# A change to a kernel

A Trainium2 kernel in Tile. Each change is traced through the code before it is run; then its result is given, and at the end why.

## The inputs

From the reference program:

~~~python
D_MODEL = 2048
BATCH = 1
SEQ = 256
DEPTH = 1
SSM_WIDTH = D_MODEL // 2
SSM_GROUP = 16
SSM_GROUPS = SSM_WIDTH // SSM_GROUP
SSM_STATE = 64
DT_MIN = 0.001
DT_MAX = 0.1
ATTN_HEADS = 8
HEAD_DIM = 128
ATTN_WIDTH = ATTN_HEADS * HEAD_DIM
MOBA_BLOCK = 256
MOBA_TOPK = 3
Q_BLOCK = 128
REL_BUCKETS = 32
REL_MAX_DIST = 128
D_FF = 4 * D_MODEL
N_MOD = 6
EPS = 1e-6
NEG_INF = -1e30
IN_WIDTH = SSM_WIDTH + 3 * ATTN_WIDTH + 2 * D_MODEL
kernel_name = "hybrid_s5_moba_gated_block"
_drawn_inputs = setup_inputs
def setup_inputs(seed: int = 0) -> dict:
    key = jax.random.key(seed)
    ks = jax.random.split(key, 24)
    f32 = jnp.float32
    nrm = lambda k, shape, s: jax.random.normal(k, shape, f32) * s
    n_idx = jnp.arange(SSM_STATE, dtype=f32)
    a_re = -0.5 + nrm(ks[4], (DEPTH, SSM_GROUPS, SSM_STATE), 0.01)
    a_im = math.pi * n_idx + nrm(ks[5], (DEPTH, SSM_GROUPS, SSM_STATE), 0.01)
    log_dt = jax.random.uniform(ks[6], (DEPTH, SSM_GROUPS), f32,
                                math.log(DT_MIN), math.log(DT_MAX))
    return {
        "x": nrm(ks[0], (BATCH, SEQ, D_MODEL), 1.0),
        "c": nrm(ks[1], (BATCH, D_MODEL), 1.0),
        "rel_bias": nrm(ks[2], (REL_BUCKETS, ATTN_HEADS), 0.5),
        "w_ada": nrm(ks[3], (DEPTH, D_MODEL, N_MOD * D_MODEL), 0.5 * D_MODEL ** -0.5),
        "b_ada": nrm(ks[7], (DEPTH, N_MOD * D_MODEL), 0.02),
        "norm_mix_g": 1.0 + nrm(ks[8], (DEPTH, D_MODEL), 0.02),
        "w_in": nrm(ks[9], (DEPTH, D_MODEL, IN_WIDTH), D_MODEL ** -0.5),
        "ssm_a_re": a_re,
        "ssm_a_im": a_im,
        "ssm_log_dt": log_dt,
        "ssm_b_re": nrm(ks[10], (DEPTH, SSM_GROUPS, SSM_STATE, SSM_GROUP), (2 * SSM_GROUP) ** -0.5),
        "ssm_b_im": nrm(ks[11], (DEPTH, SSM_GROUPS, SSM_STATE, SSM_GROUP), (2 * SSM_GROUP) ** -0.5),
        "ssm_c_re": nrm(ks[12], (DEPTH, SSM_GROUPS, SSM_GROUP, SSM_STATE), (2 * SSM_STATE) ** -0.5),
        "ssm_c_im": nrm(ks[13], (DEPTH, SSM_GROUPS, SSM_GROUP, SSM_STATE), (2 * SSM_STATE) ** -0.5),
        "ssm_d": nrm(ks[14], (DEPTH, SSM_WIDTH), 1.0),
        "w_glu": nrm(ks[15], (DEPTH, SSM_WIDTH, SSM_WIDTH), SSM_WIDTH ** -0.5),
        "b_glu": nrm(ks[16], (DEPTH, SSM_WIDTH), 0.02),
        "w_proj_ssm": nrm(ks[17], (DEPTH, SSM_WIDTH, D_MODEL), SSM_WIDTH ** -0.5),
        "w_proj_attn": nrm(ks[18], (DEPTH, ATTN_WIDTH, D_MODEL), ATTN_WIDTH ** -0.5),
        "w_out": nrm(ks[19], (DEPTH, D_MODEL, D_MODEL), D_MODEL ** -0.5),
        "norm_mlp_g": 1.0 + nrm(ks[20], (DEPTH, D_MODEL), 0.02),
        "w_ff1": nrm(ks[21], (DEPTH, D_MODEL, D_FF), D_MODEL ** -0.5),
        "w_ff2": nrm(ks[22], (DEPTH, D_FF, D_MODEL), D_FF ** -0.5),
        "norm_final_g": 1.0 + nrm(ks[23], (D_MODEL,), 0.02),
    }
def setup_inputs(seed=0):
    import zlib
    import numpy as np
    out = dict(_drawn_inputs(seed))
    spreads = {}
    factors = {'rel_bias': 3.412,
     'norm_mix_g': 8.0,
     'ssm_a_re': 64.0,
     'ssm_a_im': 64.0,
     'ssm_log_dt': 64.0,
     'ssm_b_re': 64.0,
     'ssm_b_im': 64.0,
     'ssm_c_re': 64.0,
     'ssm_c_im': 64.0,
     'w_glu': 2.732,
     'b_glu': 64.0,
     'norm_mlp_g': 6.184,
     'norm_final_g': 8.323}
    for name, (base, spread) in spreads.items():
        noise = np.random.default_rng([zlib.crc32(name.encode()), seed]).standard_normal(out[name].shape)
        drawn = base * np.exp(spread * noise) if base else spread * noise
        out[name] = __import__('jax').numpy.asarray(drawn.astype(out[name].dtype))
    for name, factor in factors.items():
        out[name] = (out[name] * factor).astype(out[name].dtype)
    return out
~~~

## The kernel

This version passes the check below. Parts that the changes do not touch are left out, as marked.

~~~python
import math
from contextlib import ExitStack
import numpy as np
import concourse.bacc as bacc
import concourse.bass as bass
import concourse.tile as tile
from concourse import mybir
from concourse.bass_utils import run_bass_kernel_spmd as _run
from concourse.masks import make_identity
F32 = mybir.dt.float32
F32R = mybir.dt.float32r
I32 = mybir.dt.int32
AF = mybir.ActivationFunctionType
OP = mybir.AluOpType
AX = mybir.AxisListType
P = 128
S = 256
D = 2048
KT = D // P
DFF = 8192
H = 8
# ... lines 22 to 34 left out
VL = 383
# ... lines 36 to 43 left out
class Kern:
    def __init__(self, ctx, tc, a, out):
# ... lines 46 to 48 left out
        self.big = e(tc.tile_pool(name="big", bufs=1))
        self.wp = e(tc.tile_pool(name="wp", bufs=3))
        self.ps = e(tc.tile_pool(name="ps", bufs=1, space=bass.MemoryType.PSUM))
        self.dr = e(tc.tile_pool(name="dr", bufs=1, space=bass.MemoryType.DRAM))
        self.bg = []
        self.credit = 0.0
        self.rate = 0.0
    def bank(self, name):
        return self.ps.tile([P, 512], F32, name=name, tag="mm", bufs=5)
    def aux(self, name):
        return self.ps.tile([P, 512], F32, name=name, tag="ax", bufs=3)
# ... lines 60 to 66 stand in the diff
    def flush(self):
        while self.bg:
            self.bg.pop(0)()
    def load(self, src, kt, c0):
        w = self.wp.tile([P, 2, 1024], F32, name="wraw", tag="wraw", bufs=3)
        self.nc.sync.dma_start(w, src[kt * P:(kt + 2) * P, c0:c0 + 1024].rearrange("(k p) c -> p k c", p=P))
        return w
    def split(self, hi, lo, src):
        self.nc.scalar.copy(hi, src)
        self.nc.vector.tensor_sub(lo, src, hi.bitcast(F32))
    def stream(self, src, kts, c0):
        for kt in kts[::2]:
            w = self.load(src, kt, c0)
            for k in range(2):
                hi = self.wp.tile([P, 1024], F32R, name="whi", tag="whi", bufs=3)
                lo = self.wp.tile([P, 1024], F32R, name="wlo", tag="wlo", bufs=3)
# ... lines 83 to 94 stand in the diff
                st, sp = i == 0 and blk % 2 == 0, i == n - 1
                nc.tensor.matmul(o, hi[:, c], xh[:, kx, :], start=st, stop=False, skip_group_check=True)
                nc.tensor.matmul(o, hi[:, c], xl[:, kx, :], start=False, stop=False, skip_group_check=True)
                nc.tensor.matmul(o, lo[:, c], xh[:, kx, :], start=False, stop=sp, skip_group_check=True)
        return banks
    def gemm_n(self, src, kts, c0, xh, xl, koff=0):
        nc = self.nc
        banks = [self.bank(f"pn{b}") for b in range(4)]
        n = len(kts)
        for i, (kt, hi, lo) in enumerate(self.stream(src, kts, c0)):
            kx = kt - koff
            for t in range(2):
                tk = slice(t * P, (t + 1) * P)
                for s in range(2):
                    o = banks[t * 2 + s]
                    c = slice(s * 512, (s + 1) * 512)
                    st, sp = i == 0, i == n - 1
                    nc.tensor.matmul(o, xh[:, kx, tk], hi[:, c], start=st, stop=False)
                    nc.tensor.matmul(o, xl[:, kx, tk], hi[:, c], start=False, stop=False)
                    nc.tensor.matmul(o, xh[:, kx, tk], lo[:, c], start=False, stop=sp)
        return banks
    def ada_start(self, col):
        acc = self.big.tile([P, 1024], F32, name="acc", tag="acc", bufs=2)
        self.nc.gpsimd.memset(acc, 0.0)
        self.nc.gpsimd.dma_start(acc[0:1, :], self.a["b_ada"][0:1, col:col + 1024])
        return acc
    def ada_unit(self, acc, col, kt):
        w = self.load(self.w_ada, kt, col)
        for k in range(2):
            self.nc.vector.scalar_tensor_tensor(acc, w[:, k, :], self.cact[:, kt + k:kt + k + 1], acc,
                                                op0=OP.mult, op1=OP.add)
    def ada_cols(self, acc, dst):
        nc = self.nc
        p = self.aux("adac")
        for i in range(8):
            nc.tensor.matmul(p[:, i:i + 1], acc[:, i * P:(i + 1) * P], self.ones[:, 0:1], start=True, stop=True)
        nc.vector.tensor_copy(dst, p[:, 0:8])
    def ada_bcast(self, acc, dst):
        nc = self.nc
        for i in range(2):
            p = self.aux("adab")
            nc.tensor.matmul(p, self.ones, acc[:, i * 512:(i + 1) * 512], start=True, stop=True)
            nc.scalar.copy(dst[:, i * 512:(i + 1) * 512], p)
    def ada_job(self, vec, half, done):
        col = vec * D + half * 1024
        st = {}
        def unit(kt):
            if kt == 0:
                st["acc"] = self.ada_start(col)
            self.ada_unit(st["acc"], col, kt)
            if kt == KT - 2:
                done(st["acc"])
        return [lambda kt=kt: unit(kt) for kt in range(0, KT, 2)]
    def col(self, name, n):
        return self.cp.tile([P, n], F32, name=name, tag=name)
    def consts(self):
        nc, a = self.nc, self.a
        self.ident = self.col("ident", P)
        make_identity(nc, self.ident)
# ... lines 154 to 156 left out
        nc.gpsimd.memset(self.eps, EPS)
        self.mpos = self.col("mpos", 1)
        nc.gpsimd.memset(self.mpos, MAGIC)
        self.mneg = self.col("mneg", 1)
# ... lines 161 to 166 stand in the diff
        r1 = self.big.tile([P, P], F32, name="rows1", tag="SW")
        q = nc.gpsimd
        q.dma_start(r1[0:16, :], a["c"].rearrange("o (r k) -> (o r) k", k=P))
        q.dma_start(r1[16:32, :], a["norm_mix_g"].rearrange("o (r k) -> (o r) k", k=P))
# ... lines 171 to 176 left out
        nc.tensor.transpose(p[:, 0:72], r1[0:72, :], self.ident[0:72, 0:72])
# ... lines 178 to 182 left out
        self.gmlp = self.cols[:, 32:48]
        self.bglu = self.cols[:, 48:56]
        self.d2 = self.cols[:, 56:72]
    def load_x(self):
        x = self.slot("X16", [P, 2, D], name="x")
# ... lines 188 to 190 left out
    def rstd(self, ss, n, name):
# ... lines 192 to 195 left out
        nc.vector.tensor_scalar(v, ss, 1.0 / D, EPS, op0=OP.mult, op1=OP.add)
# ... lines 197 to 200 left out
        nc.vector.tensor_scalar(t, t, -0.5, 1.5, op0=OP.mult, op1=OP.add)
        nc.vector.tensor_mul(s, s, t)
        return s
    def bias_prep(self):
        nc, a = self.nc, self.a
        oh = self.slot("S3", [32, VL], name="oh")
# ... lines 207 to 211 left out
        vec = self.slot("S5", [H, VL], name="bvec")
# ... lines 213 to 216 left out
    def bias_load(self):
        self.tz = self.slot("T", [P, H, S], name="tz")
        s = self.scr
        src = bass.AP(tensor=s.tensor, offset=s.offset + 127, ap=[[VL - 1, P], [P * VL, H], [1, S]])
        self.nc.gpsimd.dma_start(self.tz, src)
    def exp_acc(self, x, name):
# ... lines 223 to 226 left out
        v.tensor_scalar(xc, x, 170.0, -170.0, op0=OP.min, op1=OP.max)
        v.tensor_scalar(nn, xc, LOG2E, MAGIC, op0=OP.mult, op1=OP.add)
        v.tensor_scalar(nn, nn, MAGIC, None, op0=OP.subtract)
        v.scalar_tensor_tensor(r, nn, -LN2H, xc, op0=OP.mult, op1=OP.add)
        v.scalar_tensor_tensor(r, nn, -LN2L, r, op0=OP.mult, op1=OP.add)
        v.tensor_scalar(q, r, 1.0 / 5040, None, op0=OP.mult)
        for k in (720, 120, 24, 6, 2, 1):
            v.scalar_tensor_tensor(q, q, 1.0 / k, r, op0=OP.add, op1=OP.mult)
        v.tensor_scalar(n1, nn, 0.5, MAGIC, op0=OP.mult, op1=OP.add)
# ... lines 236 to 242 left out
    def ssm_params(self):
# ... lines 244 to 253 left out
        nc.tensor.transpose(p[:, 0:96], r2[0:96, :], self.ident[0:96, 0:96])
        par = self.col("par", 96)
        v.tensor_copy(par, p[:, 0:96])
        are, aim, ldt = par[:, 0:32], par[:, 32:64], par[:, 64:96]
        qq, s1, s2, _ = self.exp_acc(ldt, "dt")
        dt = self.col("dt", 32)
        v.scalar_tensor_tensor(dt, qq, 1.0, s1, op0=OP.add, op1=OP.mult)
# ... lines 261 to 267 left out
        v.scalar_tensor_tensor(mag, qq, 1.0, s1, op0=OP.add, op1=OP.mult)
# ... lines 269 to 271 left out
        v.scalar_tensor_tensor(em1, ss, -1.0, em1, op0=OP.add, op1=OP.add)
        n = self.col("tn", 32)
        r = self.col("tr", 32)
        v.tensor_scalar(n, th, INV2PI, MAGIC, op0=OP.mult, op1=OP.add)
        v.tensor_scalar(n, n, MAGIC, None, op0=OP.subtract)
        v.scalar_tensor_tensor(r, n, -PI1, th, op0=OP.mult, op1=OP.add)
        v.scalar_tensor_tensor(r, n, -PI2, r, op0=OP.mult, op1=OP.add)
        v.scalar_tensor_tensor(r, n, -PI3, r, op0=OP.mult, op1=OP.add)
        v.tensor_scalar(r, r, 3.141592, -3.141592, op0=OP.min, op1=OP.max)
        self.g = self.col("g", 32)
        v.tensor_scalar(self.g, r, 2.0 * INV2PI, None, op0=OP.mult)
        v.tensor_scalar(n, self.g, MAGIC, MAGIC, op0=OP.add, op1=OP.subtract)
        v.tensor_sub(self.g, self.g, n)
        sh, sn = self.col("sh", 32), self.col("sn", 32)
        nc.scalar.activation(sh, r, AF.Sin, scale=0.5)
        nc.scalar.activation(sn, r, AF.Sin)
        v.tensor_mul(sh, sh, sh)
        v.scalar_tensor_tensor(sh, sh, -2.0, mag, op0=OP.mult, op1=OP.mult)
        AB = self.col("AB", 128)
        A = AB.rearrange("p (c k j) -> p c k j", c=2, k=2)
        self.Are, self.Aim = A[:, 0], A[:, 1]
        v.tensor_add(A[:, 0, 0], mag, sh)
        v.tensor_mul(A[:, 1, 0], mag, sn)
# ... lines 295 to 301 left out
        v.scalar_tensor_tensor(A[:, 1, 1], A[:, 0, 0], 2.0, A[:, 1, 0], op0=OP.mult, op1=OP.mult)
# ... lines 303 to 315 left out
        v.tensor_mul(t, pre, aim)
        v.tensor_sub(fi, fi, t)
        v.tensor_mul(fi, fi, den)
# ... lines 319 to 350 stand in the diff
            v.tensor_mul(t2, xi, bc(ai))
            v.tensor_sub(orr, t1, t2)
            v.tensor_mul(t1, xi, bc(ar))
            v.tensor_mul(t2, xr, bc(ai))
# ... lines 355 to 361 stand in the diff
            o = slice(h * 16, (h + 1) * 16)
# ... lines 363 to 368 stand in the diff
                p = self.aux("trv")
# ... lines 370 to 380 stand in the diff
        v.tensor_mul(u2, c4(ci), ab4(self.Aim))
# ... lines 382 to 400 stand in the diff
            for k in range(4):
                t = 4 * b + k
# ... lines 403 to 426 stand in the diff
            p = self.aux("trh")
            for k in range(2):
                for t in range(2):
                    nc.tensor.transpose(p[:, k * S + t * P:k * S + (t + 1) * P],
                                        x[:, t, (kt + k) * P:(kt + k + 1) * P], self.ident)
            h = self.big.tile([P, 2, S], F32, name="htmp", tag="htmp", bufs=1)
            for k in range(2):
                nc.scalar.activation(h[:, k, :], p[:, k * S:(k + 1) * S], AF.Identity,
                                     scale=A[:, kt + k:kt + k + 1], bias=B[:, kt + k:kt + k + 1])
            self.split(self.ah[:, kt:kt + 2, :], self.al[:, kt:kt + 2, :], h)
    def attention(self, h):
        nc, v = self.nc, self.nc.vector
        sc = self.asc[:, h % 2]
        s, pT = sc[:, 0:384], sc[:, 384:768]
# ... lines 441 to 443 left out
        nc.tensor.matmul(p[:, 128:384], qT[:, P:S], kT, start=True, stop=True)
        scale = P ** -0.5
        v.scalar_tensor_tensor(s[:, 0:128], p[:, 0:128], scale, self.tz[:, h, 128:256], op0=OP.mult, op1=OP.add)
        v.scalar_tensor_tensor(s[:, 128:384], p[:, 128:384], scale, self.tz[:, h, :], op0=OP.mult, op1=OP.add)
        st = self.cp.tile([P, 6], F32, name="ast", tag="ast", bufs=2)
        v.reduce_max(st[:, 0:1], s[:, 0:128], axis=AX.X, negate=True)
        v.reduce_max(st[:, 1:2], s[:, 128:384], axis=AX.X, negate=True)
# ... lines 451 to 453 left out
        v.tensor_scalar(s[:, 0:128], s[:, 0:128], st[:, 4:5], None, op0=OP.mult)
        v.tensor_scalar(s[:, 128:384], s[:, 128:384], st[:, 5:6], None, op0=OP.mult)
        p2 = self.aux("ptr")
        for i in range(3):
            nc.tensor.transpose(p2[:, i * P:(i + 1) * P], s[:, i * P:(i + 1) * P], self.ident)
        nc.scalar.copy(pT, p2[:, 0:384])
        p3 = self.aux("pav")
        hs = slice(h * P, (h + 1) * P)
        nc.tensor.matmul(p3[:, 0:S], self.v[:, 0, hs], pT[:, 0:S], start=True, stop=True)
        nc.tensor.matmul(p3[:, P:S], self.v[:, 1, hs], pT[:, S:384], start=False, stop=True,
                         skip_group_check=True)
        nc.scalar.copy(self.yatt[:, h, :], p3[:, 0:S])
    def hop_in(self):
        self.U2 = self.slot("S4", [P, 16, P], name="u2")
        for half in range(2):
            for j4 in range(4):
                for s in range(2):
                    b = (j4 % 2) * 64 + s * 32
                    self.nc.gpsimd.dma_start(
                        self.U2[b:b + 32, 8 * half + j4 // 2:8 * half + 8:2, :],
                        self.uT[32 * j4:32 * j4 + 32, 4 * half:4 * half + 4, s, :])
    def hop_out(self):
        self.yT = self.slot("S3", [P, 8, 2, P], name="yT")
        for half in range(2):
            for j4 in range(4):
                for s in range(2):
                    b = (j4 % 2) * 64 + s * 32
                    self.nc.gpsimd.dma_start(
                        self.yT[32 * j4:32 * j4 + 32, 4 * half:4 * half + 4, s, :],
                        self.U2[b:b + 32, 8 * half + j4 // 2:8 * half + 8:2, :])
    def ssm_start(self):
        self.rw = self.slot("SV", [P, 4, 512], name="rw")
        self.ri = self.big.tile([P, 512], F32, name="ri", tag="SW")
        self.tbl = self.slot("T", [P, 2, 2, 512], name="tbl")
        self.nc.vector.memset(self.rw[:, 3].rearrange("p (j c) -> p j c", c=P)[:, :, 0:1], 0.0)
        self.nc.vector.memset(self.ri.rearrange("p (j c) -> p j c", c=P)[:, :, 0:1], 0.0)
    def jset(self, b):
        return [8 * (b // 2) + 2 * k + b % 2 for k in range(4)]
    def ssm_table(self, b):
        nc, v = self.nc, self.nc.vector
        cs, sn = self.tbl[:, b % 2, 0], self.tbl[:, b % 2, 1]
        for jj, j in enumerate(self.jset(b)):
            nc.scalar.activation(cs[:, jj * P:(jj + 1) * P], self.cvec, AF.Identity,
                                 scale=self.g[:, j:j + 1], bias=self.mpos)
        nc.scalar.activation(cs, cs, AF.Identity, bias=self.mneg)
        for jj, j in enumerate(self.jset(b)):
            c = slice(jj * P, (jj + 1) * P)
            v.scalar_tensor_tensor(cs[:, c], self.cvec, self.g[:, j:j + 1], cs[:, c],
                                   op0=OP.mult, op1=OP.subtract)
        nc.scalar.activation(sn, cs, AF.Sin, scale=SIN2PI)
# ... lines 504 to 512 stand in the diff
            t, q = j // 2, slice((j % 2) * 64, (j % 2) * 64 + 64)
# ... lines 514 to 527 stand in the diff
                v.tensor_tensor_scan(w[:, c], self.mag2[:, j:j + 1].to_broadcast([P, P]), w[:, c],
                                     0.0, op0=OP.mult, op1=OP.add)
        f = lambda z: z.rearrange("p (j c) -> p j c", c=P)
        lo = lambda z: f(z)[:, :, 0:P - 1]
        hi = lambda z: f(z)[:, :, 1:P]
        v.tensor_mul(hi(sr), lo(wr), lo(cs))
        v.tensor_mul(lo(t1), lo(wi), lo(sn))
        v.tensor_sub(hi(sr), hi(sr), lo(t1))
        v.tensor_mul(hi(si), lo(wr), lo(sn))
        v.tensor_mul(lo(t1), lo(wi), lo(cs))
        v.tensor_add(hi(si), hi(si), lo(t1))
        p = self.aux("ys")
        q = slice((b % 2) * 64, (b % 2) * 64 + 64)
        t0 = 4 * (b // 2)
        for jj, j in enumerate(js):
            c = slice(jj * P, (jj + 1) * P)
# ... lines 544 to 550 stand in the diff
        for h in range(4):
            y = self.U2[:, 4 * h:4 * h + 4, :].rearrange("p t c -> p (t c)")
            t = self.big.tile([P, 512], F32, name="gt", tag="htmp", bufs=1)
            nc.scalar.activation(t, y, AF.Square, scale=GELU_A)
            v.scalar_tensor_tensor(t, t, 1.0, y, op0=OP.add, op1=OP.mult)
            nc.scalar.activation(t, t, AF.Tanh, scale=GELU_B)
            v.scalar_tensor_tensor(y, t, 1.0, y, op0=OP.add, op1=OP.mult)
    def body(self):
# ... lines 559 to 562 left out
        A1, B1 = self.col("A1", KT), self.col("B1", KT)
        A2, B2 = self.col("A2", KT), self.col("B2", KT)
        g1b = {}
        def fin_scale(A, g, half):
            def f(acc):
                s = slice(half * 8, half * 8 + 8)
                self.ada_cols(acc, A[:, s])
                v.scalar_tensor_tensor(A[:, s], A[:, s], 1.0, g[:, s], op0=OP.add, op1=OP.mult)
            return f
        def fin_shift(B, half):
            return lambda acc: self.ada_cols(acc, B[:, half * 8:half * 8 + 8])
        def pair(i, j):
# ... lines 575 to 585 stand in the diff
        sp = self.col("ssp", 4)
        for t in range(2):
            for i in range(2):
                nc.scalar.activation(jk, x[:, t, i * 1024:(i + 1) * 1024], AF.Square,
                                     accum_out=sp[:, 2 * t + i:2 * t + i + 1])
            v.tensor_add(ss[:, t:t + 1], sp[:, 2 * t:2 * t + 1], sp[:, 2 * t + 1:2 * t + 2])
# ... lines 592 to 602 stand in the diff
        self.make_h(x, range(0, 8), A1, B1)
        self.bg, self.rate = second, 1.0
        self.qk = self.slot("S1", [P, 2, 8, S], name="qk")
        self.v = self.slot("SV", [P, 2, 1024], name="v")
        self.uT = self.slot("S3", [P, 8, 2, P], name="uT")
        def qk_evac(i, banks, add):
            for b in range(4):
                d = self.qk[:, i, 2 * b:2 * b + 2, :]
                src = banks[b].rearrange("p (k s) -> p k s", s=S)
                if add:
                    v.tensor_add(d, d, src)
                else:
                    nc.scalar.copy(d, src)
        def v_evac(banks, add):
            for b in range(4):
                d = self.v[:, b // 2, (b % 2) * 512:(b % 2 + 1) * 512]
                if add:
                    v.tensor_add(d, d, banks[b])
                else:
                    nc.scalar.copy(d, banks[b])
        def u_evac(banks, add):
            for b in range(4):
                for k in range(2):
                    d = self.uT[:, 2 * b + k]
                    src = banks[b][:, k * S:(k + 1) * S].rearrange("p (c s) -> p s c", s=2)
                    if add:
                        v.tensor_add(d, d, src)
                    else:
                        nc.scalar.copy(d, src)
        for g in range(2):
            kts = range(8 * g, 8 * g + 8)
            if g:
# ... lines 635 to 642 stand in the diff
                for h in range(H):
                    self.attention(h)
            u_evac(self.gemm_t(win, kts, 0, self.ah, self.al), g)
        self.hop_in()
        self.ssm_start()
        ga = self.slot("X16", [P, KT, S], name="ga")
        gb = self.slot("S1", [P, KT, S], name="gb")
        tabs = {}
        g1t = {}
        def fin_g1(half):
            def f(acc):
                if half == 0:
                    g1t["t"] = self.slot("S3", [P, D], name="g1b")
# ... lines 656 to 679 stand in the diff
            self.split(yh[:, 2 * k:2 * k + 2], yl[:, 2 * k:2 * k + 2], self.yatt[:, 2 * k:2 * k + 2])
        for cg in range(2):
            banks = self.gemm_t(a["w_proj_attn"][0], range(8), cg * 1024, yh, yl)
            for b in range(4):
                d = gb[:, cg * 8 + 2 * b:cg * 8 + 2 * b + 2, :].rearrange("p k s -> p (k s)")
                nc.scalar.activation(d, d, AF.Sigmoid)
                v.tensor_mul(d, d, banks[b])
        yy = self.slot("VT", [P, 2, 8, S], F32R, name="yy")
# ... lines 688 to 690 left out
        banks = self.gemm_t(a["w_glu"][0], range(8), 0, yy[:, 0], yy[:, 1])
        gg = self.slot("QT", [P, 2, 8, S], F32R, name="gg")
        for b in range(4):
            t = self.big.tile([P, 2, S], F32, name="sg", tag="htmp", bufs=1)
            for k in range(2):
                nc.scalar.activation(t[:, k], banks[b][:, k * S:(k + 1) * S], AF.Sigmoid, scale=0.5,
                                     bias=self.bglu[:, 2 * b + k:2 * b + k + 1])
            s = slice(2 * b, 2 * b + 2)
            v.tensor_mul(t, t, yT[:, s])
            self.split(gg[:, 0, s], gg[:, 1, s], t)
        mh = self.slot("AH", [P, KT, S], F32R, name="mh")
        ml = self.slot("AL", [P, KT, S], F32R, name="ml")
        for cg in range(2):
            banks = self.gemm_t(a["w_proj_ssm"][0], range(8), cg * 1024, gg[:, 0], gg[:, 1])
            for b in range(4):
                s = slice(cg * 8 + 2 * b, cg * 8 + 2 * b + 2)
                d = ga[:, s, :]
                nc.scalar.activation(d, d, AF.Sigmoid)
                for k in range(2):
                    dk = ga[:, cg * 8 + 2 * b + k, :].rearrange("p (c s) -> p s c", s=2)
                    src = banks[b][:, k * S:(k + 1) * S].rearrange("p (s c) -> p s c", s=2)
# ... lines 712 to 718 stand in the diff
            banks = self.gemm_n(a["w_out"][0], range(KT), cg * 1024, mh, ml)
            self.flush()
            for b in range(4):
                t, c = b // 2, slice(cg * 1024 + (b % 2) * 512, cg * 1024 + (b % 2) * 512 + 512)
                tmp = self.big.tile([P, 512], F32, name="xo", tag="SW", bufs=1)
                v.tensor_mul(tmp, banks[b], g1t["t"][:, c])
# ... lines 725 to 728 left out
        v.reduce_sum(ss2, sq.rearrange("p (t c) -> p t c", t=2), axis=AX.X)
        rs2 = self.rstd(ss2, 2, "r2")
        self.ah = self.slot("AH", [P, KT, S], F32R, name="h2h")
        self.al = self.slot("AL", [P, KT, S], F32R, name="h2l")
        xs = self.slot("S1", [P, 2, D], name="xs")
        for c in range(4):
# ... lines 735 to 761 stand in the diff
            for cg in range(2):
                banks = self.gemm_n(w2, range(8 * g, 8 * g + 8), cg * 1024, f[:, 0], f[:, 1], koff=8 * g)
# ... lines 764 to 770 stand in the diff
                        if g == 6:
                            v.tensor_mul(d, d, g2b[:, c])
                            v.tensor_add(x1[:, t, c], x1[:, t, c], d)
                    else:
                        v.tensor_mul(d, banks[b], g2b[:, c])
# ... lines 776 to 785 stand in the diff
        fs = self.col("fs", 2)
        v.reduce_sum(fs, fq.rearrange("p (t c) -> p t c", t=2), axis=AX.X)
        rf = self.rstd(fs, 2, "r3")
        for c in range(4):
            cc = slice(c * 512, (c + 1) * 512)
            for t in range(2):
                v.scalar_tensor_tensor(x1[:, t, cc], x1[:, t, cc], rf[:, t:t + 1], gfb[:, cc],
                                       op0=OP.mult, op1=OP.mult)
# ... lines 794 to 797 left out
def kernel(**inputs):
# ... lines 799 to 806 left out
    out = nc.dram_tensor("out_0_dram", (1, S, D), F32, kind="ExternalOutput").ap()
# ... lines 808 to 811 left out
~~~

## The check

Each version is built for the chip and then run in the instruction-level simulator with its race detector on. The run must end, and the outputs must be finite and agree with the reference within bounds. A version can fail by a data race, a semaphore race, a deadlock, NaN or inf, wrong values, a read of memory that it has not written, or a refusal by the build. The simulator fills memory that was never written with NaN and refuses most reads of bytes that still belong to an earlier tile. Tile gives a tile its slot at its first write; tiles of one tag take their slots in the order in which the code first writes them, while other ready work may be reordered; a deadlock over slots is found when the kernel is built.

## Change 1, to the kernel above

~~~diff
--- before.py
+++ after.py
@@ -60,7 +60,7 @@
     def slot(self, tag, shape, dt=F32, name=None):
         return self.big.tile(shape, dt, name=name or tag, tag=tag, bufs=1)
     def step(self, w=1.0):
-        self.credit += self.rate * w
+        self.credit = min(self.credit + self.rate * w, 3.0)
         while self.bg and self.credit >= 1.0:
             self.credit -= 1.0
             self.bg.pop(0)()
@@ -83,12 +83,15 @@
                 self.split(hi, lo, w[:, k, :])
                 yield kt + k, hi, lo
             self.step()
-    def gemm_t(self, src, kts, c0, xh, xl, koff=0):
+    def gemm_t(self, src, kts, c0, xh, xl, koff=0, mid=None):
         nc = self.nc
         banks = [self.bank(f"pt{b}") for b in range(4)]
         n = len(kts)
         for i, (kt, hi, lo) in enumerate(self.stream(src, kts, c0)):
             kx = kt - koff
+            if mid and i == n // 2:
+                self.flush()
+                mid()
             for blk in range(8):
                 o = banks[blk // 2][:, (blk % 2) * S:(blk % 2 + 1) * S]
                 c = slice(blk * P, (blk + 1) * P)
@@ -161,6 +164,8 @@
         nc.gpsimd.memset(self.mneg, -MAGIC)
         self.hpi = self.col("hpi", 1)
         nc.gpsimd.memset(self.hpi, math.pi / 2)
+        self.hmask = self.col("hmask", 2)
+        nc.vector.reduce_sum(self.hmask, self.ident.rearrange("p (e h c) -> p h e c", h=2, c=16), axis=AX.XY)
         self.cvec = self.col("cvec", P)
         nc.gpsimd.iota(self.cvec, pattern=[[1, P]], base=-64, channel_multiplier=0,
                        allow_small_or_imprecise_dtypes=True)
@@ -319,32 +324,37 @@
         self.fr, self.fi = fr, fi
     def ssm_load(self):
         nc, a = self.nc, self.a
-        bn = self.slot("AH", [32, 2, 2048], name="bnat")
-        cn = self.slot("AL", [32, 2, 2048], name="cnat")
+        nat = self.slot("S4", [P, 2048], name="nat")
         for i, s in enumerate(("re", "im")):
-            nc.gpsimd.dma_start(bn[:, i, :], a["ssm_b_" + s].rearrange("o (j h) n p -> (o j) (h n p)", h=2))
+            q = slice(32 * i, 32 * i + 32)
+            nc.gpsimd.dma_start(nat[q, :], a["ssm_b_" + s].rearrange("o (j h) n p -> (o j) (h n p)", h=2))
+            q = slice(64 + 32 * i, 96 + 32 * i)
             cv = a["ssm_c_" + s].rearrange("o (j h) p n -> (o j) h p n", h=2)
             for h in range(2):
-                nc.gpsimd.dma_start(cn[:, i, :].rearrange("j (p h n) -> j p h n", p=16, h=2)[:, :, h, :], cv[:, h])
-        self.cmp = self.slot("SV", [P, 4, 32, 16], name="cmp")
-        for i in range(2):
-            for w, src in ((0, bn), (1, cn)):
+                nc.gpsimd.dma_start(nat[q, :].rearrange("j (p h n) -> j p h n", p=16, h=2)[:, :, h, :], cv[:, h])
+        self.nat = nat
+    def ssm_compact(self):
+        nc = self.nc
+        nat = self.nat
+        self.cmp = self.slot("S5", [P, 4, 32, 16], name="cmp")
+        for w in range(2):
+            q = slice(64 * w, 64 * w + 64)
+            for g in range(2):
                 p = self.aux("trb")
-                for k in range(16):
-                    if w == 0:
-                        s = src[:, i, :].rearrange("j (m p) -> j m p", p=16)[:, :, k]
-                    else:
-                        s = src[:, i, k * P:(k + 1) * P]
-                    nc.tensor.transpose(p[:, k * 32:(k + 1) * 32], s, self.ident[0:32, 0:32])
-                nc.scalar.copy(self.cmp[:, 2 * w + i], p.rearrange("q (k j) -> q j k", j=32))
-    def ssm_build(self):
+                for k in range(8):
+                    kk = 8 * g + k
+                    s = nat[q, kk::16] if w == 0 else nat[q, kk * P:(kk + 1) * P]
+                    nc.tensor.transpose(p[:, k * 64:(k + 1) * 64], s, self.ident[q, q])
+                nc.scalar.copy(self.cmp[:, 2 * w:2 * w + 2, :, 8 * g:8 * g + 8],
+                               p.rearrange("q (k i j) -> q i j k", i=2, j=32))
+    def ssm_build1(self):
         nc, v = self.nc, self.nc.vector
-        br, bi, cr, ci = [self.cmp[:, i] for i in range(4)]
+        br, bi = self.cmp[:, 0], self.cmp[:, 1]
         w4 = self.slot("S4", [P, 4, 32, 16], name="w4")
         nr, ni, abr, abi = [w4[:, i] for i in range(4)]
-        tt = self.slot("T", [P, 2, 1024], name="tt")
-        t1 = tt[:, 0, 0:512].rearrange("p (j q) -> p j q", q=16)
-        t2 = tt[:, 1, 0:512].rearrange("p (j q) -> p j q", q=16)
+        self.tt = self.slot("T", [P, 2, 1024], name="tt")
+        t1 = self.tt[:, 0, 0:512].rearrange("p (j q) -> p j q", q=16)
+        t2 = self.tt[:, 1, 0:512].rearrange("p (j q) -> p j q", q=16)
         bc = lambda s: s[:, :, None].to_broadcast([P, 32, 16])
         def cmul(orr, oi, ar, ai, xr, xi):
             v.tensor_mul(t1, xr, bc(ar))
@@ -355,7 +365,7 @@
             v.tensor_add(oi, t1, t2)
         cmul(nr, ni, self.fr, self.fi, br, bi)
         cmul(abr, abi, self.Are[:, 0], self.Aim[:, 0], nr, ni)
-        bp = self.slot("S1", [P, 2, 32, 2, 32], name="bp")
+        self.bp = bp = self.slot("QT", [P, 2, 32, 2, 32], name="bp")
         nc.gpsimd.memset(bp, 0.0)
         for h in range(2):
             q = slice(h * 64, (h + 1) * 64)
@@ -363,6 +373,8 @@
             for i, (b0, b1) in enumerate(((abr, nr), (abi, ni))):
                 nc.scalar.copy(bp[q, i, :, 0, o], b0[q])
                 nc.scalar.copy(bp[q, i, :, 1, o], b1[q])
+    def ssm_build2(self):
+        nc = self.nc
         self.VT = self.slot("VT", [P, 2, 16, P], name="vt")
         for i in range(2):
             for b in range(4):
@@ -370,11 +382,14 @@
                 for k in range(4):
                     t = 4 * b + k
                     nc.tensor.transpose(p[:, k * P:(k + 1) * P],
-                                        bp[:, i, 2 * t:2 * t + 2].rearrange("p j s c -> p (j s c)"), self.ident)
+                                        self.bp[:, i, 2 * t:2 * t + 2].rearrange("p j s c -> p (j s c)"), self.ident)
                 nc.scalar.copy(self.VT[:, i, 4 * b:4 * b + 4, :], p.rearrange("q (k n) -> q k n", n=P))
-        ca = self.slot("S3", [P, 2, 32, 2, 16], name="ca")
-        u1 = tt[:, 0].rearrange("p (j k q) -> p j k q", k=2, q=16)
-        u2 = tt[:, 1].rearrange("p (j k q) -> p j k q", k=2, q=16)
+    def ssm_build3(self):
+        nc, v = self.nc, self.nc.vector
+        cr, ci = self.cmp[:, 2], self.cmp[:, 3]
+        self.ca = ca = self.slot("S4", [P, 2, 32, 2, 16], name="ca")
+        u1 = self.tt[:, 0].rearrange("p (j k q) -> p j k q", k=2, q=16)
+        u2 = self.tt[:, 1].rearrange("p (j k q) -> p j k q", k=2, q=16)
         ab4 = lambda s: s.rearrange("p k j -> p j k")[:, :, :, None].to_broadcast([P, 32, 2, 16])
         c4 = lambda s: s[:, :, None, :].to_broadcast([P, 32, 2, 16])
         v.tensor_mul(u1, c4(cr), ab4(self.Are))
@@ -382,19 +397,12 @@
         v.tensor_sub(ca[:, 0], u1, u2)
         v.tensor_mul(u1, c4(cr), ab4(self.Aim))
         v.tensor_mul(u2, c4(ci), ab4(self.Are))
-        v.tensor_add(ca[:, 1], u1, u2)
-        self.QT = self.slot("QT", [P, 2, 32, 2, 32], name="qt")
-        cpad = self.slot("S5", [P, 2, 32, 32], name="cpad")
-        nc.gpsimd.memset(self.QT, 0.0)
-        nc.gpsimd.memset(cpad, 0.0)
-        for h in range(2):
-            q = slice(h * 64, (h + 1) * 64)
-            o = slice(h * 16, (h + 1) * 16)
-            for i in range(2):
-                sc = 1.0 if i == 0 else -1.0
-                nc.scalar.activation(self.QT[q, i, :, :, o], ca[q, i], AF.Copy, scale=sc)
-                nc.scalar.activation(cpad[q, i, :, o], (cr, ci)[i][q], AF.Copy, scale=sc)
-        self.RT = self.slot("RT", [P, 16, 64], name="rt")
+        v.scalar_tensor_tensor(ca[:, 1], u1, -1.0, u2, op0=OP.mult, op1=OP.subtract)
+        nc.scalar.activation(ci, ci, AF.Copy, scale=-1.0)
+    def ssm_build4(self):
+        nc, v = self.nc, self.nc.vector
+        cmp, ca, bp = self.cmp, self.ca, self.bp
+        self.RT = self.slot("RT", [P, 16, 2, 2, 16], name="rt")
         nc.gpsimd.memset(self.RT, 0.0)
         for b in range(4):
             p = self.aux("rk")
@@ -403,24 +411,37 @@
                 for e in range(2):
                     j = 2 * t + e
                     for si in range(2):
-                        pr = slice(e * 64 + si * 32, e * 64 + si * 32 + 32)
+                        m = e * 64 + si * 32
                         for so in range(si, 2):
-                            o = p[pr, k * 64 + so * 32:k * 64 + so * 32 + 32]
+                            o = p[m:m + 32, k * 32 + so * 16:k * 32 + so * 16 + 16]
                             for i in range(2):
-                                rhs = cpad[:, i, j, :] if so == si else self.QT[:, i, j, 0, :]
+                                rhs = cmp[:, 2 + i, j, :] if so == si else ca[:, i, j, 0, :]
                                 nc.tensor.matmul(o, bp[:, i, j, 1, :], rhs, start=i == 0, stop=i == 1,
-                                                 tile_position=(0, e * 64 + si * 32))
-            pv = p[:, 0:256].rearrange("q (k m) -> q k m", m=64)
+                                                 tile_position=(0, m))
+            pv = p[:, 0:128].rearrange("q (k s c) -> q k s c", s=2, c=16)
             for e in range(2):
-                q0 = slice(e * 64, e * 64 + 32)
-                q1 = slice(e * 64 + 32, e * 64 + 64)
-                nc.scalar.copy(self.RT[q0, 4 * b:4 * b + 4, :], pv[q0])
-                nc.scalar.copy(self.RT[q1, 4 * b:4 * b + 4, 32:64], pv[q1, :, 32:64])
+                for si in range(2):
+                    q = slice(e * 64 + si * 32, e * 64 + si * 32 + 32)
+                    for so in range(si, 2):
+                        for h in range(2):
+                            nc.scalar.activation(self.RT[q, 4 * b:4 * b + 4, so, h, :], pv[q, :, so, :], AF.Copy,
+                                                 scale=self.hmask[q, h:h + 1])
+        rt = self.RT.rearrange("p t s h c -> p t (s h c)")
         for t in range(16):
             for e in range(2):
                 q = slice(e * 64, e * 64 + 64)
-                v.scalar_tensor_tensor(self.RT[q, t, :], self.ident[q, q], self.d2[q, t:t + 1], self.RT[q, t, :],
+                v.scalar_tensor_tensor(rt[q, t, :], self.ident[q, q], self.d2[q, t:t + 1], rt[q, t, :],
                                        op0=OP.mult, op1=OP.add)
+        self.rtf = rt
+    def ssm_build5(self):
+        nc = self.nc
+        self.QT = self.slot("QT", [P, 2, 32, 2, 32], name="qt")
+        nc.gpsimd.memset(self.QT, 0.0)
+        for h in range(2):
+            q = slice(h * 64, (h + 1) * 64)
+            o = slice(h * 16, (h + 1) * 16)
+            for i in range(2):
+                nc.scalar.copy(self.QT[q, i, :, :, o], self.ca[q, i])
     def make_h(self, x, kts, A, B):
         nc = self.nc
         for kt in range(kts[0], kts[-1] + 1, 2):
@@ -504,9 +525,11 @@
         nc.scalar.activation(cs, cs, AF.Abs)
         nc.scalar.activation(cs, cs, AF.Sin, scale=-2.0 * math.pi, bias=self.hpi)
         return cs, sn
-    def ssm_batch(self, b, tab):
+    def ssm_in(self, b, tabs):
         nc, v = self.nc, self.nc.vector
-        cs, sn = tab
+        if b + 1 < 8:
+            tabs[b + 1] = self.ssm_table(b + 1)
+        cs, sn = self.cur = tabs.pop(b)
         pr, pi = self.aux("vr"), self.aux("vi")
         js = self.jset(b)
         for jj, j in enumerate(js):
@@ -514,14 +537,19 @@
             c = slice(jj * P, (jj + 1) * P)
             for i, p in ((0, pr), (1, pi)):
                 nc.tensor.matmul(p[:, c], self.VT[q, i, t, :], self.U2[q, t, :], start=True, stop=True)
-        wr, wi, t1, sr = [self.rw[:, i] for i in range(4)]
-        si = self.ri
+        wr, wi, t1 = [self.rw[:, i] for i in range(3)]
         v.tensor_mul(wr, pr, cs)
         v.tensor_mul(t1, pi, sn)
         v.tensor_add(wr, wr, t1)
         v.tensor_mul(wi, pi, cs)
         v.tensor_mul(t1, pr, sn)
         v.tensor_sub(wi, wi, t1)
+    def ssm_out(self, b):
+        nc, v = self.nc, self.nc.vector
+        cs, sn = self.cur
+        js = self.jset(b)
+        wr, wi, t1, sr = [self.rw[:, i] for i in range(4)]
+        si = self.ri
         for w in (wr, wi):
             for jj, j in enumerate(js):
                 c = slice(jj * P, (jj + 1) * P)
@@ -544,7 +572,7 @@
             o = p[q, c]
             nc.tensor.matmul(o, self.QT[:, 0, j].rearrange("p s c -> p (s c)"), sr[:, c], start=True, stop=False)
             nc.tensor.matmul(o, self.QT[:, 1, j].rearrange("p s c -> p (s c)"), si[:, c], start=False, stop=False)
-            nc.tensor.matmul(o, self.RT[q, t0 + jj, :], self.U2[q, t0 + jj, :], start=False, stop=True)
+            nc.tensor.matmul(o, self.rtf[q, t0 + jj, :], self.U2[q, t0 + jj, :], start=False, stop=True)
         nc.scalar.copy(self.U2[q, t0:t0 + 4, :], p[q].rearrange("q (k c) -> q k c", c=P))
     def ssm_gelu(self):
         nc, v = self.nc, self.nc.vector
@@ -575,11 +603,11 @@
             return [f for ab in zip(i, j) for f in ab]
         first = pair(self.ada_job(1, 0, fin_scale(A1, self.gmix, 0)), self.ada_job(0, 0, fin_shift(B1, 0)))
         second = pair(self.ada_job(1, 1, fin_scale(A1, self.gmix, 1)), self.ada_job(0, 1, fin_shift(B1, 1)))
-        first.pop(0)()
-        first.pop(0)()
+        for f in first[:4]:
+            f()
         self.bias_prep()
         self.ssm_load()
-        for f in first[:6]:
+        for f in first[4:10]:
             f()
         ss = self.col("ssx", 2)
         jk = self.slot("RT", [P, 1024], name="junk")
@@ -592,11 +620,8 @@
         rs = self.rstd(ss, 2, "r1")
         for t in range(2):
             nc.scalar.activation(x[:, t, :], x[:, t, :], AF.Copy, scale=rs[:, t:t + 1])
-        self.ssm_params()
-        for f in first[6:]:
+        for f in first[10:]:
             f()
-        self.ssm_build()
-        self.bias_load()
         self.ah = self.slot("AH", [P, KT, S], F32R, name="ah")
         self.al = self.slot("AL", [P, KT, S], F32R, name="al")
         win = a["w_in"][0]
@@ -635,8 +660,19 @@
                 self.flush()
                 self.make_h(x, kts, A1, B1)
             qk_evac(0, self.gemm_t(win, kts, 1024, self.ah, self.al), g)
+            if g == 0:
+                self.ssm_params()
+                self.ssm_compact()
             qk_evac(1, self.gemm_t(win, kts, 2048, self.ah, self.al), g)
+            if g == 0:
+                self.ssm_build1()
+                self.ssm_build2()
             v_evac(self.gemm_n(win, kts, 3072, self.ah, self.al), g)
+            if g == 0:
+                self.ssm_build3()
+                self.ssm_build4()
+                self.ssm_build5()
+                self.bias_load()
             if g:
                 self.asc = self.slot("S4", [P, 2, 768], name="asc")
                 self.yatt = self.slot("S5", [P, 8, S], name="yatt")
@@ -656,24 +692,24 @@
                 self.ada_bcast(acc, g1t["t"][:, half * 1024:(half + 1) * 1024])
             return f
         late = []
-        for half in range(2):
-            late += self.ada_job(4, half, fin_scale(A2, self.gmlp, half))
-            late += self.ada_job(3, half, fin_shift(B2, half))
-        self.bg, self.rate = late, 0.25
+        late += pair(self.ada_job(4, 0, fin_scale(A2, self.gmlp, 0)), self.ada_job(3, 0, fin_shift(B2, 0)))
+        late += self.ada_job(2, 0, fin_g1(0)) + self.ada_job(2, 1, fin_g1(1))
         tabs[0] = self.ssm_table(0)
+        bgl = []
+        for b in range(8):
+            bgl += [lambda b=b: self.ssm_in(b, tabs), lambda b=b: self.ssm_out(b)]
+            bgl += late[2 * b:2 * b + 2]
+        self.bg, self.rate = bgl, 1.0
         for i in range(4):
             dst, c0 = ((ga, 4096), (ga, 5120), (gb, 6144), (gb, 7168))[i]
-            for b in (2 * i, 2 * i + 1):
-                if b + 1 < 8:
-                    tabs[b + 1] = self.ssm_table(b + 1)
-                self.ssm_batch(b, tabs.pop(b))
             banks = self.gemm_t(win, range(KT), c0, self.ah, self.al)
             for b in range(4):
                 nc.scalar.copy(dst[:, (i % 2) * 8 + 2 * b:(i % 2) * 8 + 2 * b + 2, :],
                                banks[b].rearrange("p (k s) -> p k s", s=S))
+        self.flush()
         self.ssm_gelu()
         self.hop_out()
-        self.rate = 0.7
+        self.bg, self.rate = late[16:], 1.0
         yh = self.slot("SV", [P, 8, S], F32R, name="yh")
         yl = self.slot("S4", [P, 8, S], F32R, name="yl")
         for k in range(4):
@@ -712,7 +748,6 @@
                     v.scalar_tensor_tensor(dk, src, 0.5, dk, op0=OP.mult, op1=OP.mult)
                 v.tensor_add(d, d, gb[:, s, :])
                 self.split(mh[:, s], ml[:, s], d)
-        self.bg += self.ada_job(2, 0, fin_g1(0)) + self.ada_job(2, 1, fin_g1(1))
         x1 = self.load_x()
         sq = self.col("sq", 8)
         for cg in range(2):
@@ -735,27 +770,33 @@
             for t in range(2):
                 nc.scalar.activation(xs[:, t, c * 512:(c + 1) * 512], x1[:, t, c * 512:(c + 1) * 512], AF.Copy,
                                      scale=rs2[:, t:t + 1])
-            self.make_h(xs, range(4 * c, 4 * c + 4), A2, B2)
+            if c < 2:
+                self.make_h(xs, range(4 * c, 4 * c + 4), A2, B2)
         g2b = self.slot("S4", [P, D], name="g2b")
         gfb = self.slot("S5", [P, D], name="gfb")
         nc.gpsimd.dma_start(gfb, a["norm_final_g"].rearrange("(o d) -> o d", o=1).to_broadcast([P, D]))
         def fin_g2(half):
             return lambda acc: self.ada_bcast(acc, g2b[:, half * 1024:(half + 1) * 1024])
-        self.bg = self.ada_job(5, 0, fin_g2(0)) + self.ada_job(5, 1, fin_g2(1))
-        self.rate = 0.3
+        late2 = self.ada_job(5, 0, fin_g2(0)) + self.ada_job(5, 1, fin_g2(1))
+        self.bg = pair(self.ada_job(4, 1, fin_scale(A2, self.gmlp, 1)), self.ada_job(3, 1, fin_shift(B2, 1)))
+        self.rate = 2.0
         w1, w2 = a["w_ff1"][0], a["w_ff2"][0]
-        acc = self.slot("S1", [P, 2, D], name="y2")
         ffs = {}
-        def ff1(g):
-            f = self.slot(("VT", "QT")[g % 2], [P, 2, 8, S], F32R, name="ff")
+        def ff_act(g, banks, part=None):
+            f = self.slot(("VT", "QT")[(1 - g if g < 2 else g) % 2], [P, 2, 8, S], F32R, name="ff")
             ffs[g] = f
-            banks = self.gemm_t(w1, range(KT), g * 1024, self.ah, self.al)
             for b in range(4):
                 t = self.big.tile([P, 512], F32, name="fr", tag="htmp", bufs=1)
-                nc.scalar.activation(t, banks[b], AF.Relu)
+                if part is None:
+                    nc.scalar.activation(t, banks[b], AF.Relu)
+                else:
+                    v.tensor_add(t, banks[b], part[:, b, :])
+                    nc.scalar.activation(t, t, AF.Relu)
                 nc.scalar.activation(t, t, AF.Square)
                 self.split(f[:, 0, 2 * b:2 * b + 2].rearrange("p k s -> p (k s)"),
                            f[:, 1, 2 * b:2 * b + 2].rearrange("p k s -> p (k s)"), t)
+        def ff1(g):
+            ff_act(g, self.gemm_t(w1, range(KT), g * 1024, self.ah, self.al))
         fq = self.col("fq", 8)
         def ff2(g):
             f = ffs.pop(g)
@@ -764,7 +805,7 @@
                 for b in range(4):
                     t, c = b // 2, slice(cg * 1024 + (b % 2) * 512, cg * 1024 + (b % 2) * 512 + 512)
                     d = acc[:, t, c]
-                    if g == 0:
+                    if g == 1:
                         nc.scalar.copy(d, banks[b])
                     elif g < 7:
                         v.tensor_add(d, d, banks[b])
@@ -776,10 +817,23 @@
                         v.tensor_add(x1[:, t, c], x1[:, t, c], d)
                         nc.scalar.activation(d, x1[:, t, c], AF.Square,
                                              accum_out=fq[:, t * 4 + cg * 2 + b % 2:t * 4 + cg * 2 + b % 2 + 1])
-        ff1(0)
-        for g in range(1, 8):
+        part = self.slot("S3", [P, 4, 512], name="part")
+        banks = self.gemm_t(w1, range(0, 8), 0, self.ah, self.al)
+        for b in range(4):
+            nc.scalar.copy(part[:, b, :], banks[b])
+        def second_half():
+            for c in (2, 3):
+                self.make_h(xs, range(4 * c, 4 * c + 4), A2, B2)
+            self.bg, self.rate = late2, 0.3
+        ff_act(1, self.gemm_t(w1, range(KT), 1024, self.ah, self.al, mid=second_half))
+        ff_act(0, self.gemm_t(w1, range(8, KT), 0, self.ah, self.al), part)
+        acc = self.slot("S1", [P, 2, D], name="y2")
+        ff2(1)
+        ff1(2)
+        ff2(0)
+        for g in range(3, 8):
             ff1(g)
-            if g == 5:
+            if g == 6:
                 self.flush()
             ff2(g - 1)
         ff2(7)
~~~

### Trace

1. Hunks, in order.
 - `step` caps `credit` at 3.0.
 - `gemm_t` gains `mid`, called at `i == n // 2` after a flush.
 - `consts` adds `hmask`.
 - `ssm_load` packs B and C into `nat` (tag S4). `ssm_compact` makes `cmp` (S5).
 - `ssm_build` splits into five: `w4` S4, `tt` T, `bp` moves S1 to QT, `ca` moves S3 to S4 with a negated imaginary part, `cpad` goes, RT is built through `hmask`.
 - `ssm_batch` splits into `ssm_in` and `ssm_out`, run as background units.
 - `body`: ssm stages sit between g=0 GEMMs, ada jobs are reordered, `ff1` group 0 is split by `part` (S3), and the ff order is 1, 0, 2, 3 and on.

2. `hmask`: `p (e h c) -> p h e c` with h=2, c=16 gives e=4. Reducing XY over identity row p leaves 1 at h=(p//16)%2. The output is [128,2] F32, and `make_identity` is coded earlier in `consts`.

3. `nat`: rows 0-31 b_re, 32-63 b_im, 64-95 c_re, 96-127 c_im, each 2·64·16 = 2048 floats wide. The C DMAs for h=0 and h=1 together cover every column, so no NaN remains.

4. `ssm_compact`, w=0, kk=0: `nat[0:64, 0::16]` is [64,128], and its transpose fills p[:, 0:64]. For w=1, kk=15, rows 64-127 and columns 1920:2048 go with `self.ident[q, q]`, also starting at partition 64, so both operands agree. Eight blocks of 64 make 512 columns, one bank. Column k·64+i·32+j is read back as `q i j k` into `cmp[:, 2w+i, j, 8g+k]`. That is the old layout. Each bank uses a single row range.

5. Does the sign survive? Previously QT[1] and cpad[1] took scale -1. Now `ca[:, 1]` is -u1-u2, and `nc.scalar.activation(ci, ci, AF.Copy, scale=-1.0)` follows both reads of `ci`. `build4` reads `cmp[:, 3]`, now -ci. `build5` copies `ca` unscaled. The values match.

6. Is RT right without `cpad`? `bp[k, m]` is nonzero only where k's half equals m's 16-block, so out[m,c] already belongs to h=m//16. Multiplying by `hmask[q, h]` puts it in block h and zero in the other, which is the old block diagonal at column so·32+h·16+c. For si=1, so=0 the PSUM columns are unwritten, but the loop `for so in range(si, 2)` never reads them; RT there holds the memset zero.

7. PSUM in `build4`: each (k, e, si, so) group is a start/stop pair in quadrant m=e·64+si·32. The next start in that quadrant comes after the previous stop. The PSUM page of the Trainium skill says first_mm clears bits and not data, so completed groups stand. The largest column is 3·32+16+16=128, matching `p[:, 0:128]`. The per-partition `scale` is a [32,1] SBUF operand on ScalarE, a form already used with `AF.Copy` on `x`.

8. Tags in the g=0 phase.
 - S4: nat, w4, ca, asc, U2; each one's last read is coded before the next first write.
 - S5: bvec, cmp, yatt.
 - T: tt (last read in `build3`), then tz, tbl.
 - QT: bp is last read in `build4`; the QT memset comes in `build5`.
 - RT: junk, then RT.
 - S1 now goes to qk, and SV to v.
 The sizes are 8 KiB for nat/cmp/ca and 16 KiB for bp/QT, no more than other tiles of those tags. The tag of the tile `r2` inside `ssm_params` is left out.

9. Background order. Before the ga loop `bg` has been empty, so credit is 3. Step 1 pops three units (`ssm_in(0)`, `ssm_out(0)`, one ada); later steps pop one each; 32 units end at step 30 of 32. `ssm_in(b)` writes table (b+1)%2, whose earlier reader `ssm_out(b-1)` came before. `self.cur` is read by `ssm_out(b)` before the next `ssm_in`. vr and vi are consumed inside `ssm_in`, so three aux slots suffice. `flush()` precedes `ssm_gelu`.

10. `late[16:]` is `ada_job(2, 0)` and `(2, 1)`, now begun before w_proj_attn with credit 2. Step 1 pops three, so unit 8 (`fin_g1(0)`) falls at step 6, inside the second attn GEMM. That writes `g1b` in S3, where `yT` lives. Is `yT` still needed? Yes: `v.tensor_mul(t, t, yT[:, s])` comes after w_glu. So g1b's first write must wait for readers that stand later in the code.

11. Is that a cycle? Waiting: two `adab` copies, holding two of three ax tiles. The yT readers need the yy slot VT (its readers are done), w_glu's wraw/whi/wlo, mm banks freed by the attn multiply, and htmp. None depends on g1b. No ax tile is asked for between step 6 and the gg loop. `ada_job(2, 1)` takes the other `acc` slot and finishes at unit 16, step 14, in w_proj_ssm, after gg. Its first `adab` takes the third ax slot and the second waits, but neither blocks yT. The release depends on all accessors, and other ready work may be reordered, so the copy simply lands late. No cycle shows; it would fail only if a blocked copy held back ScalarE's later work.

12. g1b is read at w_out, after both halves in code. `x1` in X16 follows the last ga read.

13. The mlp. `xs` is scaled for all four c; only kt 0-7 of `ah` are made at first, from A2 half 0, finished in the ssm phase. `gemm_t(range(0, 8))` reads only those. Rate 2.0 with credit 3 pops 3+2+2+2=9 in four steps, then eight more before i=8 of group 1, covering all 16 units; the flush finds nothing left. `mid` then writes `ah[:, 8:16]` before the matmul of kt=8 reads it. kt=8's `hi` and `lo` occupy one slot each meanwhile, and `make_h` needs neither. Four mm banks stay open, and `make_h` uses ax banks.

14. `part` (S3) is first written after g1b's last read. `v.tensor_add(t, banks[b], part[:, b, :])` has one PSUM input. Group 0's second piece restarts its banks with `st` at i==0 and adds `part` before Relu, so the sum is whole.

15. ff slots: g=1 VT, g=0 QT, g=2 VT after `ff2(1)`, g=3 QT after `ff2(0)`, then alternating. `acc` (S1) is first written by `ff2(1)` under `if g == 1: copy`, after xs is finished; g=0, 2..6 add. `g2b` is complete by the `flush` at g=6 at the latest, before `ff2(6)` uses it. The name `acc` is bound before `ff2` is called.

16. Weighing: no wrong index, sign or unwritten read appears. The riskiest new access is g1b's write into S3 over the live `yT`; it closes because the `yT` readers, ending at `v.tensor_mul(t, t, yT[:, s])`, need nothing that waits on g1b. A slot deadlock there is the leading alternative, and the unseen tag in `ssm_params` comes second. The forecast is a pass.

Verdict before the run: it passes the check (chance of passing: 69 in 100).

### Result

The version passed the check.

## Why change 1 passed

A near version deadlocked:

~~~text
DeadlockException: Deadlock detected!
Tile fr_9300 (needed by I-9301, InstActivation from kernel.py::791) is waiting for a slot of tag 'htmp' of pool 'big' (bufs=1); all of that tag's slots are held by fr_9295.
Tile ff_9294 (needed by I-9298, InstTensorCopy from kernel.py::75) is waiting for a slot of tag 'VT' of pool 'big' (bufs=1); all of that tag's slots are held by ff_8486.
Tile whi_9371 (needed by I-9373, InstTensorCopy from kernel.py::75) is waiting for a slot of tag 'whi' (without tag= or offset=, a tile's tag is its name) of pool 'wp' (bufs=3); all of that tag's slots are held by whi_9321, whi_9337, whi_9355.
[cut]
~~~

From that version to this one:

~~~diff
--- before.py
+++ after.py
@@ -784,5 +784,5 @@
         ffs = {}
         def ff_act(g, banks, part=None):
-            f = self.slot(("VT", "QT")[g % 2], [P, 2, 8, S], F32R, name="ff")
+            f = self.slot(("VT", "QT")[(1 - g if g < 2 else g) % 2], [P, 2, 8, S], F32R, name="ff")
             ffs[g] = f
             for b in range(4):
~~~

The easiest place to break is the single buffer behind each of the tags "VT" and "QT" in the feed-forward part. The change makes group 1's `ff` before group 0's and consumes group 1 first: `ff_act(1, ...)`, `ff_act(0, ...)`, `ff2(1)`, `ff1(2)`, `ff2(0)`.

`(1 - g if g < 2 else g) % 2` puts group 1 in VT, group 0 in QT and group 2 in VT. When group 2 is written, `ff2(1)` has already been coded as the last reader of VT. Group 3 takes QT after `ff2(0)`.

With plain `g % 2`, group 0 sat in VT and group 2 wanted VT too, while group 0's reader `ff2(0)` is coded after `ff1(2)`. The message shows this: `ff_9294` waits for VT held by `ff_8486`, likely groups 2 and 0. The copy I-9298 in `split` therefore cannot run, `fr_9295` keeps the only `htmp`, and `fr_9300` waits. `fr_9295` was written from the first of group 2's banks, so its three unread banks likely hold three of the five "mm" slots, and `ff2(0)` cannot get its four; the waiting `whi_9371` likely belongs to its stream.

The deciding rule, from the check and the code, is that a `bufs=1` tag passes on only after its holder's last reader, and tiles of one tag are first written in code order.

On a chip. No chip run of this version is shown, and a pass in the simulator leaves that open.

The trace in hindsight. The forecast was right. Step 15 decided it: "g=2 VT after `ff2(1)`, g=3 QT after `ff2(0)`" is the order the near version lacked. It did not say what the swapped index prevents, and step 16 named the write of `g1b` into S3 as the riskiest access instead.

Step 13 is false in "then eight more before i=8". After 3+2+2+2=9, only 7 of the 16 units remain, popped 2+2+2+1; the flush does find nothing left.

The result settles the doubt of steps 10, 11 and 16: no slot deadlock over `g1b` was found. Step 8 left the tag of `r2` open, and step 11 leaned on the left-out lines after `yy`; the pass covers both in the simulator.

To carry over. When a change reorders producers and consumers of tiles that alternate between two single-buffer tags, list tag, first write and last read for each tile in code order, and check that every holder's last reader is coded before the next tile's first write, or else that the reader needs nothing that waits on that write.
